# A change to a kernel

A Trainium2 kernel in raw Bass. Each change is traced through the code before it is run; then its result is given, and at the end why.

## The inputs

From the reference program:

~~~python
D_MODEL = 1024
BATCH = 1
SEQ = 256
DEPTH = 2
CHUNK = 64
PLE_DIM = 256
EPS = 1e-6
N_EVEN = (DEPTH + 1) // 2
N_ODD = DEPTH // 2
MIX_WIDTH = D_MODEL
A_HEADS = 8
A_HEAD_DIM = MIX_WIDTH // 2 // A_HEADS
A_WIDTH = A_HEADS * A_HEAD_DIM
GMLP_BLOCK = 128
B_WIDTH = MIX_WIDTH - A_WIDTH
CONV_W = 3
AB_IN = 2 * A_WIDTH + 3 * B_WIDTH
C_HEAD_DIM = 128
C_HEADS = D_MODEL // C_HEAD_DIM
C_WIDTH = C_HEADS * C_HEAD_DIM
D_FF = ((8 * D_MODEL // 3 + 127) // 128) * 128
N_EXPERTS = 8
TOP_K = 2
E_FF = 7 * D_MODEL // 2
kernel_name = "hybrid_gmlp_shortconv_hgrn2_moe_trunk"
_drawn_inputs = setup_inputs
def setup_inputs(seed: int = 0) -> dict:
    key = jax.random.key(seed)
    ks = iter(jax.random.split(key, 32))
    f32 = jnp.float32
    def nrm(shape, scale):
        return jax.random.normal(next(ks), shape, f32) * scale
    return {
        "x": nrm((BATCH, SEQ, D_MODEL), 1.0),
        "p": nrm((DEPTH, BATCH, SEQ, PLE_DIM), 1.0),
        "norm_g": 1.0 + nrm((DEPTH, 4, D_MODEL), 0.1),
        "w_in_ab": nrm((N_EVEN, D_MODEL, AB_IN), D_MODEL ** -0.5),
        "a_ln_g": 1.0 + nrm((N_EVEN, A_WIDTH), 0.1),
        "a_ln_b": nrm((N_EVEN, A_WIDTH), 0.1),
        "a_ws": nrm((N_EVEN, A_HEADS, GMLP_BLOCK, GMLP_BLOCK), GMLP_BLOCK ** -0.5),
        "a_bs": 1.0 + nrm((N_EVEN, A_HEADS, GMLP_BLOCK), 0.1),
        "b_conv": nrm((N_EVEN, CONV_W, B_WIDTH), CONV_W ** -0.5),
        "w_out_ab": nrm((N_EVEN, MIX_WIDTH, D_MODEL), MIX_WIDTH ** -0.5),
        "ffn_w_gu": nrm((N_EVEN, D_MODEL, 2 * D_FF), D_MODEL ** -0.5),
        "ffn_w_down": nrm((N_EVEN, D_FF, D_MODEL), D_FF ** -0.5),
        "w_in_c": nrm((N_ODD, D_MODEL, 4 * C_WIDTH), D_MODEL ** -0.5),
        "lb_param": nrm((DEPTH, C_WIDTH), 0.5),
        "c_onorm_g": 1.0 + nrm((N_ODD, C_WIDTH), 0.1),
        "w_out_c": nrm((N_ODD, C_WIDTH, D_MODEL), C_WIDTH ** -0.5),
        "w_router": nrm((N_ODD, D_MODEL, N_EXPERTS), D_MODEL ** -0.5),
        "b_router": nrm((N_ODD, N_EXPERTS), 0.01),
        "e_w_gu": nrm((N_ODD, N_EXPERTS, D_MODEL, 2 * E_FF), D_MODEL ** -0.5),
        "e_w_down": nrm((N_ODD, N_EXPERTS, E_FF, D_MODEL), E_FF ** -0.5),
        "ple_w_proj": nrm((DEPTH, PLE_DIM, D_MODEL), PLE_DIM ** -0.5),
        "ple_w_gate": nrm((DEPTH, D_MODEL, D_MODEL), D_MODEL ** -0.5),
    }
def setup_inputs(seed=0):
    import zlib
    import numpy as np
    out = dict(_drawn_inputs(seed))
    spreads = {}
    factors = {}
    for name, (base, spread) in spreads.items():
        noise = np.random.default_rng([zlib.crc32(name.encode()), seed]).standard_normal(out[name].shape)
        drawn = base * np.exp(spread * noise) if base else spread * noise
        out[name] = __import__('jax').numpy.asarray(drawn.astype(out[name].dtype))
    for name, factor in factors.items():
        out[name] = (out[name] * factor).astype(out[name].dtype)
    return out
~~~

## The kernel

This version passes the check below. Parts that the changes do not touch are left out, as marked.

~~~python
from contextlib import ExitStack
import concourse.bass as bass
from concourse import mybir
ALU = mybir.AluOpType
ACT = mybir.ActivationFunctionType
AXX = mybir.AxisListType.X
F32 = mybir.dt.float32
F32R = mybir.dt.float32r
BF16 = mybir.dt.bfloat16
I32 = mybir.dt.int32
U8 = mybir.dt.uint8
P = 128
RING = 6
# ... lines 14 to 16 left out
N = 512
EPS = 1e-6
V_N00, V_N02, V_N10, V_N12, V_LB0, V_LB1, V_ABS, V_CONV, V_ON, V_COLS = 0, 8, 16, 24, 32, 40, 48, 56, 68, 76
def trunk(nc, x_d, pT_d, columns_d, norm_g, w_in_ab, a_ln_g, a_ln_b, wsT_d, w_out_ab, ffn_w_gu,
# ... lines 21 to 26 left out
    FF = ffn_w_down.shape[1]
    FB = FF // 256
    E = e_w_down.shape[1]
    EF = e_w_down.shape[2]
    EU = EF // N
    ITEM = 6 * EU
    CAP = 96
    MAIN = 4 * CAP
    XTRA = T * P * 2 // (CAP + 1)
    assert 3 * CAP >= T * P
    ITEMS = E + XTRA
# ... lines 38 to 43 left out
    G_PLE0 = G_FFN + 3 * FB
    G_INC = G_PLE0 + 5
    G_OUTC = G_INC + 16
    G_MOE = G_OUTC + 4
    assert G_MOE % RING == 0 and ITEM % RING == 0 and G_MOE % RAW == 0
    with ExitStack() as ctx:
# ... lines 50 to 54 left out
        w_hi = sb("w_hi", [P, RING, GW], F32R)
        w_lo = sb("w_lo", [P, RING, GW], F32R)
# ... lines 57 to 63 left out
        he = sb("he", [P, MAIN])
        SC = sb("SC", [P, 9 * 1024 + 8])
        ident = sb("ident", [P, P])
        ident16 = sb("ident16", [P, P], BF16)
        ones = sb("ones", [P, P], BF16)
        before = sb("before", [P, P], BF16)
# ... lines 70 to 73 left out
        junk = sb("junk", [P, T * D], BF16)
# ... lines 75 to 86 left out
        PS = ctx.enter_context(nc.psum_tensor("PS", [P, 8, N], F32))
# ... lines 88 to 103 left out
        PAIRS = (FB - 3) // 2 - 1
# ... lines 105 to 109 left out
        hh = junk[:, :].bitcast(F32)[:, N:2 * N]
        selT = junk[:, :].bitcast(F32).rearrange("p (t n) -> p t n", t=T)[:, :, MAIN:N]
# ... lines 112 to 152 left out
        raw_full = [(sem(f"raw_full{i}a"), sem(f"raw_full{i}b")) for i in range(RING)]
        hi_done, lo_done, used = sem("hi_done"), sem("lo_done"), sem("used")
# ... lines 155 to 173 left out
        silu_done, h_ready, cur_step = sem("silu_done"), sem("h_ready"), sem("cur_step")
        hT_psum, hT_act, hT_ready = sem("hT_psum"), sem("hT_act"), sem("hT_ready")
# ... lines 176 to 200 left out
        def raw_slot(g):
            return g % RAW if g < G_MOE else g % RING
# ... lines 203 to 205 left out
        def raw_count(g, turns):
            if g < G_MOE:
                return turns * (16 * RING // RAW) + 16 * (g // RAW + 1)
            return turns * 16 + 16 * ((g - G_MOE) // RING + 1 + (G_MOE // RAW if g % RING < RAW else 0))
# ... lines 210 to 233 left out
        def _(sp):
            def load(g, src, turns=0, first=False):
                back = RAW if g < G_MOE or first else RING
                for s in range(2):
                    part = slice(s * HW, (s + 1) * HW)
                    if g >= RAW:
                        free = lo_done if g < G_MOE or first else used
                        sp.wait_ge(free, turns * 2 * RING + (2 * (g - back) + s + 1))
# ... lines 242 to 261 left out
            with sp.Fori(0, (FB - 1) // 2) as it:
# ... lines 263 to 265 left out
            load_down(G_PLE0 - 1, FB - 1)
# ... lines 267 to 283 left out
            def unit_gu(g, e, u, turns, first=False):
                for q in range(4):
                    if first and q == RAW:
                        sp.wait_ge(o_ready, T)
                    src = e_w_gu[bass.ds(e, 1), bass.ds(u * 4 + q, 1), :, :]
                    load(g + q, src.rearrange("e g p n -> p (e g n)"), turns, first and q < RAW)
            def unit_down(g, e, u, turns):
                for j in range(2):
                    for s in range(2):
                        src = dn[bass.ds(e, 1), bass.ds(u * (N * D) + (2 * j + s) * P * D, P * D)]
                        sp.wait_ge(used, turns * 2 * RING + (2 * (g + j - RING) + s + 1))
                        sp.dma_start(raw_part(g + j, s), src.rearrange("e (p m) -> p (e m)", p=P)).then_inc(
                            raw_full[raw_slot(g + j)][s], 16)
            def load_item(i, e, following):
                with sp.Fori(0, EU - 1) as u:
                    unit_gu(G_MOE + 4, e, u + 1, i * EU + u)
                    unit_down(G_MOE + 8, e, u, i * EU + u)
                if following is not None:
                    unit_gu(G_MOE + ITEM - 2, following, 0, i * EU)
                    unit_down(G_MOE + ITEM + 2, e, EU - 1, i * EU)
                else:
                    unit_down(G_MOE + ITEM - 2, e, EU - 1, i * EU)
                    load_proj(1, G_MOE + ITEM, i * EU)
# ... lines 307 to 311 left out
            last_item = sp.value_load(itab[0:1, 0:1], min_val=E - 1, max_val=ITEMS - 1)
            with sp.If(last_item > E - 1):
                with sp.Fori(E - 1, last_item) as i:
# ... lines 315 to 317 left out
            e = sp.value_load(itab[0:1, bass.ds(last_item - (E - 2), 1)], min_val=0, max_val=E - 1)
            load_item(last_item, e, None)
            load_gate(1, G_MOE + 1, last_item * EU + EU)
# ... lines 321 to 327 left out
        def _(pool):
# ... lines 329 to 333 left out
            step(pool.memset(ident[:, :], 0.0))
            step(pool.affine_select(out=ident[:, :], in_=ident[:, :], compare_op=ALU.not_equal, fill=1.0, base=0,
# ... lines 336 to 403 left out
            last_item = pool.value_load(itab[0:1, 0:1], min_val=E - 1, max_val=ITEMS - 1)
            with pool.Fori(1, last_item) as i:
                fetch_rows(i)
                write_rows(i)
            write_rows(last_item)
            pool.wait_ge(rows_written, last_item * 16 + 16)
            pool.wait_ge(gat_done, last_item * 2 + 4)
# ... lines 411 to 413 left out
            pool.wait_ge(used, last_item * (EU * 2 * RING) + (2 * (G_MOE + ITEM - 4)))
# ... lines 415 to 419 left out
        def _(pe):
            def split_matmul(out, a_hi, a_lo, b_hi, b_lo, start, stop):
                pe.matmul(out, a_hi, b_hi, start=start, stop=False, skip_group_check=True)
                pe.matmul(out, a_lo, b_hi, start=False, stop=False, skip_group_check=True)
                return pe.matmul(out, a_hi, b_lo, start=False, stop=stop, skip_group_check=True)
            banks_of = ((0, 1), (2, 3), (4, 5), (6, 7), (4, 6), (5, 7), (4, 1), (5, 2))
            OUT, OUT_FINAL = 4, 6
            def part(g, s, t, pair, h, first, last):
                for j in (2 * s, 2 * s + 1):
                    r = slice(j * N, (j + 1) * N)
                    tok = slice(t * P, (t + 1) * P)
                    m = split_matmul(PS[:, banks_of[pair][t], :], xT_hi[:, HK * h + j, tok], xT_lo[:, HK * h + j, tok],
                                     w_hi[:, g % RING, r], w_lo[:, g % RING, r],
                                     first and j == 0, last and j == HK - 1)
                return m
            def half_granule(g, pair, h, first, last, turns=0):
                for s in range(2):
                    pe.wait_ge(lo_done, turns * 2 * RING + (2 * g + s + 1))
                    for t in range(T):
                        m = part(g, s, t, pair, h, first, last)
                    m.then_inc(used, 1)
            def seg(g, pair, h, t, first, last, ready=None, closing=False, turns=0):
                if ready is not None:
                    pe.wait_ge(xT_ready, 2 * (ready + t) + h + 1)
                for s in range(2):
                    if t == 0:
                        pe.wait_ge(lo_done, turns * 2 * RING + (2 * g + s + 1))
                    m = part(g, s, t, pair, h, first, last)
                    if t == T - 1:
                        m.then_inc(used, 1)
# ... lines 450 to 452 left out
            def tile_by_tile(granules, ready, turn=(), closing=False, turns=0):
                for t in range(T):
                    for g, pair, h, first, last in granules:
                        if g == granules[-1][0] and t < len(turn):
                            turn[t]()
                        seg(g, pair, h, t, first, last, ready, closing and last, turns)
            def turn_half(src, t, b, final=False):
                for j in range(HK):
                    kt = HK * b + j
                    m = pe.transpose(PS[:, tile_bank(t, final) + b, j * P:(j + 1) * P], src[:, t, kt * P:(kt + 1) * P],
                                     ident[:, :])
# ... lines 464 to 472 left out
            def warm(n):
                for _ in range(n):
                    pe.matmul(PS[:, 2, :], zeros[:, 0:P], zeros[:, :], start=True, stop=True, skip_group_check=True)
            def hold(n, bank):
                for _ in range(n):
                    pe.matmul(PS[:, bank, :], zeros[:, 0:P], zeros[:, :], start=False, stop=True, skip_group_check=True)
# ... lines 479 to 490 left out
            for k in range(HK):
                for t in range(T):
                    c = (k % 2) * SEQ + t * P
                    m = pe.transpose(PS[:, 2 + k // 2, c:c + P], xb[:, t, k * P:(k + 1) * P], ident[:, :])
# ... lines 495 to 498 left out
            for k in range(HK):
                for t in range(T):
                    c = (k % 2) * SEQ + t * P
                    m = pe.transpose(PS[:, 4 + k // 2, c:c + P], bg[:, t, k * P:(k + 1) * P], ident[:, :])
# ... lines 503 to 507 left out
            for h in range(AH):
                o = PS[:, 2 + h // 4, (h % 4) * P:(h % 4 + 1) * P].rearrange("p (t d) -> p t d", t=T)
                m = pe.matmul(o, wsT[:, h, :], vc[:, :, h * AD:(h + 1) * AD], start=True, stop=True,
                              skip_group_check=True)
# ... lines 512 to 516 left out
            for k in range(HK):
                for t in range(T):
                    c = (k % 2) * SEQ + t * P
                    m = pe.transpose(PS[:, k // 2, c:c + P], ya[:, t, k * P:(k + 1) * P], ident[:, :])
# ... lines 521 to 532 left out
            def ffn_turn(n, b):
                pe.wait_ge(h_ready, n)
                hv = hh.rearrange("p (t q r) -> p t r q", t=T, r=2)
                for r in range(2):
                    for t in range(T):
                        c = (r * T + t) * P
                        m = pe.transpose(PS[:, 2 * (b % 2), c:c + P], hv[:, t, r, :], ident[:, :])
                m.then_inc(hT_psum, 1)
            def down_part(g, r, c, t, start, stop, turned=hT_views):
                w = slice(r * D + c * N, r * D + (c + 1) * N)
                return split_matmul(PS[:, 4 + 2 * t + c, :], turned[0][:, r * T + t, :], turned[1][:, r * T + t, :],
                                    w_hi[:, g % RING, w], w_lo[:, g % RING, w], start, stop)
            def down_half(g, r, turns=0, first=False):
                pe.wait_ge(lo_done, turns * 2 * RING + (2 * g + r + 1))
                for c in range(2):
                    for t in range(T):
                        m = down_part(g, r, c, t, first and r == 0, False)
                m.then_inc(used, 1)
            def ffn_down(g, n, turns=0, first=False):
                pe.wait_ge(hT_ready, n)
                for r in range(2):
                    down_half(g, r, turns, first)
            def ffn_last(g, n):
                pe.wait_ge(hT_ready, n)
                pe.wait_ge(lo_done, 2 * g + 2)
                for t in range(T):
                    for c in range(2):
                        for r in range(2):
                            m = down_part(g, r, c, t, False, r == 1, hT_last)
                            if t == T - 1 and c == 1:
                                m.then_inc(used, 1)
# ... lines 564 to 591 left out
            pe.wait_ge(hT_ready, FB - 1)
            down_half(G_FFN + 13, 0, PAIRS)
            ffn_turn(FB, 4)
            down_half(G_FFN + 13, 1, PAIRS)
            ffn_last(G_PLE0 - 1, FB)
            def proj_half(layer, g, kk, turns=0, counts=(1, 1)):
                pe.wait_ge(lo_done, turns * 2 * RING + (2 * g + kk + 1))
                for c in range(2):
                    for t in range(T):
                        a_hi, a_lo = (v[:, kk * T + t, :] for v in pT_split[layer])
                        w = slice(kk * D + c * N, kk * D + (c + 1) * N)
                        m = split_matmul(PS[:, embed_banks[layer][2 * c + t], :], a_hi, a_lo,
                                         w_hi[:, g % RING, w], w_lo[:, g % RING, w], kk == 0, kk == 1)
                if counts[kk]:
                    m.then_inc(used, counts[kk])
# ... lines 607 to 620 left out
            def proj_part(n, s):
# ... lines 622 to 625 left out
                m.then_inc(used, 1)
            def proj_quarter(n, s, t):
# ... lines 628 to 631 left out
                if t == T - 1:
                    m.then_inc(used, 1)
            def turn_heads(src, signal):
                for hd in range(HEADS):
                    for t in range(T):
                        c = (hd % 2) * SEQ + t * P
                        m = pe.transpose(PS[:, 4 + hd // 2, c:c + P], src[:, t, hd * P:(hd + 1) * P], ident[:, :])
                    if hd % 2:
                        m.then_inc(signal, 1)
            def level(n):
                pe.wait_ge(qk_ready, n + 1)
                for hd in range(HEADS):
                    for t in range(T):
                        if n == 0:
                            for a in range(0, P, 32):
                                c = (hd * T + t) * 32
                                strip = slice(t * P + a, t * P + a + 32)
                                m = pe.matmul(PS[a:a + 32, 4, c:c + 32], kT[:, hd, strip], qT[:, hd, strip],
                                              start=True, stop=True, skip_group_check=True)
                        elif n == 7:
                            c = (hd % 4 * T + t) * (P // 2)
                            half = slice(t * P, t * P + P // 2)
                            m = pe.matmul(PS[0:P // 2, level_bank(7) + hd // 4, c:c + P // 2], kT[:, hd, half],
                                          qT[:, hd, t * P + P // 2:(t + 1) * P], start=True, stop=True,
                                          skip_group_check=True)
                        elif n == 6:
                            for m_ in range(2):
                                a = m_ * (P // 2)
                                c = (hd % 4 * T + t) * (P // 2) + m_ * 32
                                m = pe.matmul(PS[a:a + 32, level_bank(6) + hd // 4, c:c + 32],
                                              kT[:, hd, t * P + a:t * P + a + 32],
                                              qT[:, hd, t * P + a + 32:t * P + a + 64], start=True, stop=True,
                                              skip_group_check=True)
                        else:
                            w = 2 ** (n - 1)
                            for a in range(0, P, 32):
                                c = (hd % 4 * T + t) * (P // 2) + a // 2
                                strip = slice(t * P + a, t * P + a + 32)
                                m = pe.matmul(PS[a:a + 32, level_bank(n) + hd // 4, c:c + 16].rearrange(
# ... lines 671 to 673 left out
                                              start=True, stop=True, skip_group_check=True)
# ... lines 675 to 711 left out
            def weigh_values(t):
                pe.wait_ge(attn_ready, t + 1)
                for hd in range(HEADS):
                    o = PS[:, o_bank(t) + hd // 4, (hd % 4) * P:(hd % 4 + 1) * P]
                    m = pe.matmul(o, attn[:, hd, t, :], iv[:, t, hd * HD:(hd + 1) * HD], start=True, stop=(t == 0),
                                  skip_group_check=True)
                    if t == 1:
                        m = pe.matmul(o, attx[:, hd, :], iv[:, 0, hd * HD:(hd + 1) * HD], start=False, stop=True,
                                      skip_group_check=True)
# ... lines 721 to 725 left out
            for hd in range(HEADS):
                m = pe.matmul(PS[:, 6 + hd // 4, (hd % 4) * P:(hd % 4 + 1) * P], kT[:, hd, 0:P], qT[:, hd, P:SEQ],
                              start=True, stop=True, skip_group_check=True)
# ... lines 729 to 742 left out
            for t in range(T):
# ... lines 744 to 747 left out
                for k in range(KT):
# ... lines 749 to 752 left out
                    m = pe.matmul(PS[:, 0, t * E:(t + 1) * E], x_cols[:, t, k, :], wr[:, k, :],
                                  start=(k == 0), stop=(k == KT - 1), skip_group_check=True)
# ... lines 755 to 758 left out
            pe.matmul(PS[:, 1, 0:E], before[:, :], chosen[:, 0, :], start=True, stop=True, skip_group_check=True)
            pe.matmul(PS[:, 1, E:2 * E], before[:, :], chosen[:, 1, :], start=True, stop=False, skip_group_check=True)
            pe.matmul(PS[:, 1, E:2 * E], ones[:, :], chosen[:, 0, :], start=False, stop=True,
                      skip_group_check=True).then_inc(cnt_done, 1)
            pe.matmul(PS[:, 4, 0:E], ones[:, :], chosen[:, 0, :], start=True, stop=False, skip_group_check=True)
            pe.matmul(PS[:, 4, 0:E], ones[:, :], chosen[:, 1, :], start=False, stop=True,
                      skip_group_check=True).then_inc(total_done, 1)
            def gather(quarter):
                for k in (2 * quarter, 2 * quarter + 1):
                    for t in range(T):
                        m = pe.matmul(PS[:, GATHERED[quarter], (k % 2) * P:(k % 2) * P + CAP], xn[:, t, k * P:(k + 1) * P],
                                      sel[:, t, 0:CAP], start=(t == 0), stop=(t == T - 1), skip_group_check=True)
                m.then_inc(gat_done, 1)
            def turn_sel():
                for t in range(T):
                    m = pe.matmul(PS[0:CAP, 3, t * P:(t + 1) * P], sel16[:, t, 0:CAP], ident16[:, :], start=True, stop=True,
                                  skip_group_check=True)
                m.then_inc(tsel_psum, 1)
            def turn_xg(n):
                pe.wait_ge(x_rows, n * 16)
                for k in range(KT):
                    m = pe.transpose(PS[:, 6 + k // HK, (k % HK) * P:(k % HK) * P + CAP], xg_rows[0:CAP, k * P:(k + 1) * P],
                                     ident[0:CAP, 0:CAP])
                    if k % HK == HK - 1:
                        m.then_inc(gat_done, 1)
            def turn_rows():
                for t in range(T):
                    for a in range(2):
                        for c in range(0, CAP, 32):
                            m = pe.matmul(PS[c:c + 32, 3, 0:2], sel16[:, t, c:c + 32], pick[:, t, a, :],
                                          start=(t == 0 and a == 0), stop=(t == T - 1 and a == 1), skip_group_check=True)
                m.then_inc(rows_psum, 1)
            def strips(bank, tokens, w, start, stop):
                for k in range(CAP // 32):
                    pe.matmul(PS[CAP:P, bank, k * P:(k + 1) * P], tokens[k], w[:, MAIN:N], start=start and k == 0, stop=stop,
                              skip_group_check=True)
                    m = pe.matmul(PS[32 * k:32 * (k + 1), bank, 0:MAIN], tokens[k], w[:, 0:MAIN], start=start, stop=stop,
                                  skip_group_check=True)
                return m
            def landed(g, s, turns):
                pe.wait_ge(raw_full[raw_slot(g)][s], raw_count(g, turns))
            def unit_gu(g, turns, sides=(0, 1), quarters=False):
                for side in sides:
                    for k in range(KT):
                        h, j = k // HK, k % HK
                        if quarters and j % 2 == 0:
                            pe.wait_ge((xg_act, xg_ready)[j // 2], h + 1)
                        granule = g + 2 * side + h
                        if j % 2 == 0:
                            landed(granule, j // 2, turns)
                        m = strips(side, [xe[:, k, c:c + 32] for c in range(0, CAP, 32)],
# ... lines 810 to 822 stand in the diff
                    tokens = [he[:, b * P + a:b * P + a + 32] for a in range(0, CAP, 32)]
                else:
                    tokens = [he[:, k * P + CAP:(k + 1) * P] for k in range(3)]
                return strips(4 + c, tokens, raw_part(g + j, r)[:, c * N:(c + 1) * N], start, stop)
            def unit_down(g, n, turns, first=False):
                pe.wait_ge(hT_ready, n)
                for j in range(2):
                    for r in range(2):
                        landed(g + j, r, turns)
                        for c in range(2):
                            m = down_round(g, j, r, c, first and j == 0 and r == 0, True)
                        m.then_inc(used, 1)
            def last_down(g, n, turns):
                pe.wait_ge(hT_ready, n)
                for j, r, c in ((0, 0, 0), (0, 0, 1), (0, 1, 0), (0, 1, 1), (1, 0, 0), (1, 1, 0), (1, 0, 1), (1, 1, 1)):
                    if c == 0:
                        landed(g + j, r, turns)
                    m = down_round(g, j, r, c, False, j == 1 and r == 1)
                    if c == 1:
                        m.then_inc(used, 1)
                    elif j == 1 and r == 1:
                        m.then_inc(y_half, 1)
            def item(i, last, first=False):
# ... lines 846 to 871 stand in the diff
                    pe.wait_ge(selT_ready, 1)
                    last_down(G_MOE + ITEM - 2, i * EU + (FB + EU), i * EU)
            warm(3)
            pe.wait_ge(xn_ready, T)
            pe.wait_ge(sel_ready, 1)
            for quarter in range(4):
                gather(quarter)
            unit_gu(G_MOE, 0, (0,), True)
            pe.wait_ge(sel_ready, 2)
            turn_rows()
            unit_gu(G_MOE, 0, (1,))
            item(0, False, True)
            pe.wait_ge(table_ready, 1)
            last_item = pe.value_load(itab[0:1, 0:1], min_val=E - 1, max_val=ITEMS - 1)
            with pe.Fori(1, last_item) as i:
                item(i, False)
            item(last_item, True)
            def scatter(t, c):
                pe.matmul(PS[:, (4, 1)[t] + c, :], selT[0:CAP, t, :], ye[0:CAP, c * N:(c + 1) * N], start=True, stop=True,
                          skip_group_check=True).then_inc(sc_done, 1)
            for c in range(2):
                pe.wait_ge(ye_act, c + 1)
                pe.wait_ge(ye_rest, c + 1)
                scatter(0, c)
            proj_half(1, G_MOE, 1, 0, (0, 2))
            for c in range(2):
                scatter(1, c)
            turn_x(4, 0, True)
# ... lines 900 to 906 left out
        def _(act):
            def hi(g, turns=0):
                for s in range(2):
                    part = slice(s * HW, (s + 1) * HW)
                    if g >= RING:
                        act.wait_ge(used, turns * 2 * RING + (2 * (g - RING) + s + 1))
                    act.wait_ge(raw_full[raw_slot(g)][s], raw_count(g, turns))
                    act.activation(w_hi[:, g % RING, part], raw_part(g, s), ACT.Copy).then_inc(hi_done, 1)
            def product(g, turns=0):
                act.wait_ge(used, turns * 2 * RING + 2 * g)
# ... lines 917 to 919 left out
            def xT_half(t, n, v, b, final=False):
                act.wait_ge(xT_psum, 2 * T * n + 2 * t + b + 1)
                if v is None:
                    act.activation(xT_hi[:, HK * b:HK * (b + 1), t * P:(t + 1) * P],
                                   PS[:, tile_bank(t, final) + b, :].rearrange("p (k c) -> p k c", k=HK),
                                   ACT.Copy).then_inc(xT_act, 1)
                    return
                for j in range(HK):
                    kt, src = HK * b + j, PS[:, tile_bank(t, final) + b, j * P:(j + 1) * P]
                    m = act.activation(xT_hi[:, kt, t * P:(t + 1) * P], src, ACT.Copy,
# ... lines 930 to 953 left out
            act.activation(sg[:, 0:1], ones[:, 0:1], ACT.Copy)
# ... lines 955 to 962 left out
            for k in range(KT):
                m = act.activation(wr[:, k, :], wr[:, k, :], ACT.Copy, scale=vcol[:, V_N12 + k:V_N12 + k + 1])
# ... lines 965 to 972 left out
            by_tile(xb, PS[:, 2:4, :], ACT.Copy, 0, xb_ready)
            his(9, 12)
            product(G_AB + 8)
            by_tile(bg, PS[:, 6:8, :], ACT.Copy, 0, bg_ready)
            act.wait_ge(cT_psum, 1)
            act.activation(cT[:, :, 2:SEQ + 2], PS[:, 2:4, :].rearrange("p b (k s) -> p (b k) s", k=2),
                           ACT.Copy).then_inc(cT_ready, 1)
# ... lines 980 to 982 left out
            act.activation(xT_hi[:, HK:KT, :], ybT, ACT.Copy).then_inc(yb_act, 1)
# ... lines 984 to 987 left out
            act.activation(xT_hi[:, 0:HK, :], PS[:, 0:2, :].rearrange("p b (k s) -> p (b k) s", k=2),
                           ACT.Copy).then_inc(ya_act, 1)
# ... lines 990 to 1007 left out
            def hT(n, b):
                act.wait_ge(hT_psum, n)
                act.activation(hT_hi[:, :], PS[:, b, :], ACT.Copy).then_inc(hT_act, 1)
# ... lines 1011 to 1037 left out
            hT(FB - 1, 2)
            ffn_block(1, PAIRS)
            act.wait_ge(hT_psum, FB)
            act.activation(hT_last[0], PS[:, 0, :].rearrange("p (k c) -> p k c", k=HK), ACT.Copy).then_inc(hT_act, 1)
            def pT(n):
                act.wait_ge(p_full, 16 * n)
                act.activation(pT_split[n - 1][0], pT_in.rearrange("p (k c) -> p k c", c=P), ACT.Copy).then_inc(pT_act, 1)
# ... lines 1045 to 1074 left out
            by_tile(f_nat[:, :, 0:N], PS[:, 0:2, :], ACT.Copy, 2, f_evac)
            his(59, 61)
            product(G_INC + 4)
            by_tile(f_nat[:, :, N:D], PS[:, 2:4, :], ACT.Copy, 2, f_evac)
            his(61, 62)
            product(G_INC + 6)
            by_tile(q_nat[:, :, 0:N], PS[:, 0:2, :], ACT.Copy, 2, q_evac)
# ... lines 1082 to 1087 left out
            by_tile(q_nat[:, :, N:D], PS[:, 2:4, :], ACT.Copy, 2, q_evac)
# ... lines 1089 to 1095 left out
            by_tile(iv[:, :, 0:N], PS[:, 0:2, :], ACT.Copy, 2, i_evac)
            hi(67)
            product(G_INC + 12)
            by_tile(iv[:, :, N:D], PS[:, 2:4, :], ACT.Copy, 2, i_evac)
            act.wait_ge(at_done, 6)
            act.wait_ge(met, 1)
            for a in range(0, P, 32):
                c = a // 2
                m = act.activation(attn[a:a + 16, :, :, a + 16:a + 32].rearrange("p h t n -> p (h t) n"),
                                   PS[a:a + 16, level_bank(5):level_bank(5) + 2, :].rearrange(
                                       "p b (g n) -> p (b g) n", n=P // 2)[:, :, c:c + 16], ACT.Copy)
# ... lines 1107 to 1109 left out
            for a in range(0, P, P // 2):
                c = a // 2
                act.activation(attn[a:a + 32, :, :, a + 32:a + 64].rearrange("p h t n -> p (h t) n"),
                               PS[a:a + 32, level_bank(6):level_bank(6) + 2, :].rearrange(
                                   "p b (g n) -> p (b g) n", n=P // 2)[:, :, c:c + 32], ACT.Copy)
            act.wait_ge(at_done, 8)
            act.activation(attn[0:P // 2, :, :, P // 2:P].rearrange("p h t n -> p (h t) n"),
                           PS[0:P // 2, level_bank(7):level_bank(7) + 2, :].rearrange("p b (g n) -> p (b g) n", n=P // 2),
                           ACT.Copy).then_inc(attn_ready, 1)
# ... lines 1119 to 1138 left out
            def x_columns(t):
                act.wait_ge(xT_psum, 2 * T * 5 + 2 * t + 2)
                act.activation(x_cols[:, t, HK:KT, :],
                               PS[:, tile_bank(t, False) + 1, :].rearrange("p (k c) -> p k c", k=HK), ACT.Copy).then_inc(columns_by_act, 1)
            def scale_x(t):
                act.wait_ge(rstd_ready, 3 * T + t + 1)
                act.activation(xn[:, t, :], x[:, t, :], ACT.Copy, scale=rstd(3, t)).then_inc(xn_ready, 1)
            for c in range(2):
                act.wait_ge(y_half, Y_OUTC + c + 1)
                square_psum(0, c)
            square_half(0, 0)
            square_half(0, 1)
            x_columns(0)
            for c in range(2):
                product(G_OUTC + 2 + 2 * c)
                square_psum(1, c)
            scale_x(0)
            square_half(1, 0)
            square_half(1, 1)
            x_columns(1)
            scale_x(1)
            for quarter in (0, 2):
                act.wait_ge(gat_done, quarter + 1)
                for k in (2 * quarter, 2 * quarter + 1):
                    m = act.activation(xe[:, k, :], PS[:, GATHERED[quarter], (k % 2) * P:(k % 2) * P + CAP], ACT.Copy,
                                       scale=vcol[:, V_N12 + k:V_N12 + k + 1])
                m.then_inc(xg_act, 1)
            act.wait_ge(lg_max, 1)
            act.activation(rt[:, 2 * E:4 * E], rt[:, 4 * E:6 * E], ACT.Exp).then_inc(lg_exp, 1)
            def xg(n):
                act.wait_ge(gat_done, n * 2 + 1)
                for k in range(HK):
                    m = act.activation(xe[:, k, :], PS[:, 6, k * P:k * P + CAP], ACT.Copy,
                                       scale=vcol[:, V_N12 + k:V_N12 + k + 1])
# ... lines 1173 to 1181 stand in the diff
                    act.wait_ge(raw_full[j][s], raw_count(G_MOE + j, turns))
                    act.activation(w_hi[:, j, part], raw_part(G_MOE + j, s), ACT.Copy).then_inc(hi_done, 1)
            act.activation(wr[:, 0, 0:1], ones[:, 0:1], ACT.Silu)
            def output(g, turns):
                product(g, turns)
                halves = yo.rearrange("p (c n) -> p c n", c=2)
                act.activation(halves[0:CAP, :, 0:MAIN], PS[0:CAP, 4:6, 0:MAIN], ACT.Copy)
                for k in range(3):
                    m = act.activation(halves[32 * k:32 * (k + 1), :, MAIN:N], PS[CAP:P, 4:6, k * P:(k + 1) * P], ACT.Copy)
                m.then_inc(y_evac, 1)
            def item(i, last, first=False):
                product(G_MOE + 2, i * EU)
                unit_silu()
                if not first:
# ... lines 1196 to 1202 stand in the diff
                                   ACT.Copy).then_inc(selT_ready, 1)
                def unit(u, end):
                    product(G_MOE + 8, i * EU + u)
                    unit_silu()
                    if last and end is None:
                        pT(2)
                        hi_tail(0, i * EU + EU)
                    if end:
# ... lines 1211 to 1217 stand in the diff
                    act.wait_ge(rank_ready, 1)
                    act.wait_ge(y_loaded, 32)
                    for t in range(T):
                        act.activation(acc[:, t, :], acc[:, t, :], ACT.Copy, scale=by_rank[:, 0, t:t + 1]).then_inc(acc_scaled, 1)
                unit(EU - 2, None if last else True)
            item(0, False, True)
            act.wait_ge(table_ready, 1)
            last_item = act.value_load(itab[0:1, 0:1], min_val=E - 1, max_val=ITEMS - 1)
            with act.Fori(1, last_item) as i:
                item(i, False)
            item(last_item, True)
            ended = last_item * EU + EU
            for j in (1, 2, 3):
                hi_tail(j, ended)
            act.wait_ge(lo_done, 2 * G_MOE + 2)
            for c in range(2):
                if c == 0:
                    act.wait_ge(y_half, Y_MOE + 1)
                else:
                    product(G_MOE, ended)
                act.activation(ye[0:CAP, c * N:c * N + MAIN], PS[0:CAP, 4 + c, 0:MAIN], ACT.Copy).then_inc(ye_act, 1)
            def square_acc(t):
                for c in range(2):
                    act.wait_ge(acc_done, T + 2 * t + c + 1)
                    square_y(t, c, acc[:, t, c * N:(c + 1) * N])
            square_acc(0)
            hi_tail(4, ended)
# ... lines 1245 to 1257 left out
        def _(dve):
# ... lines 1259 to 1267 left out
            def lo_half(g, s, turns=0):
                part = slice(s * HW, (s + 1) * HW)
                dve.wait_ge(hi_done, turns * 2 * RING + (2 * g + s + 1))
                dve.tensor_tensor(w_lo[:, g % RING, part], raw_part(g, s), w_hi[:, g % RING, part].bitcast(F32),
# ... lines 1272 to 1314 left out
            def xT_half(t, n, v, b, final=False):
                dve.wait_ge(xT_act, 2 * T * (5 if final else n) + 2 * t + b + 1)
                if v is None:
# ... lines 1318 to 1358 left out
            emit(dve.tensor_copy(ident16[:, :], ident[:, :]))
# ... lines 1360 to 1380 left out
            dve.wait_ge(used, 2 * (G_AB + 6))
# ... lines 1382 to 1436 left out
            for c in range(2):
                dve.wait_ge(used, 2 * (G_OUT + 3 + c))
# ... lines 1439 to 1447 left out
            def hidden(n, b):
                dve.wait_ge(silu_done, n)
                for t in range(T):
                    cols = slice(t * 256, (t + 1) * 256)
                    m = dve.scalar_tensor_tensor(out=hh[:, cols], in0=PS[:, 2 * (b % 2) + t, 256:512], scalar=rstd(1, t),
                                                 in1=sg[:, cols], op0=ALU.mult, op1=ALU.mult)
                m.then_inc(h_ready, 1)
            def hT(n, b):
                dve.wait_ge(hT_act, n)
                dve.tensor_tensor(hT_lo[:, :], PS[:, b, :], hT_hi[:, :].bitcast(F32), ALU.subtract).then_inc(hT_ready, 1)
# ... lines 1458 to 1478 left out
            hT(FB - 1, 2)
            ffn_block(1, PAIRS)
            dve.wait_ge(hT_act, FB)
            dve.tensor_tensor(hT_last[1], PS[:, 0, :].rearrange("p (k c) -> p k c", k=HK), hT_last[0].bitcast(F32),
                              ALU.subtract).then_inc(hT_ready, 1)
# ... lines 1484 to 1504 left out
            dve.wait_ge(used, 2 * G_PLE0)
# ... lines 1506 to 1547 left out
            def meet_diagonal():
                for a in range(0, P, 32):
                    square = ident[a:a + 32, a:a + 32].unsqueeze(1).broadcast_to([32, T * HEADS, 32])
# ... lines 1551 to 1629 left out
            for c in range(2):
                dve.wait_ge(used, 2 * (G_OUTC + 2 + 2 * c))
# ... lines 1632 to 1678 left out
                                          vcol[:, V_N12 + k:V_N12 + k + 1], None, ALU.mult)
                m.then_inc(xg_ready, 1)
            emit(dve.tensor_copy(tab[0][:, :, 1:E + 1], slot.rearrange(tE, t=T)))
            emit(dve.memset(pick[:, :, 1, 1:2], 0.0))
            emit(dve.tensor_copy(pick[:, :, 0, 1:2], marks[:, 1:1 + T].unsqueeze(2)))
            rows, row_ranks = row[:, :, 1:E + 1], row_rank[:, :, 1:E + 1]
            emit(dve.tensor_scalar(row_ranks, rank.rearrange(tE, t=T), -2.0, float(SEQ), ALU.add, ALU.mult))
            step(dve.scalar_tensor_tensor(out=rows, in0=slot.rearrange(tE, t=T), scalar=-1.0,
                                          in1=marks[:, 1:1 + T].unsqueeze(2).broadcast_to([P, T, E]),
                                          op0=ALU.mult, op1=ALU.add))
            def select(col):
                dve.tensor_copy(pick[:, :, 0, 0:1], row[:, :, bass.ds(col, 1)])
                dve.tensor_copy(pick[:, :, 1, 0:1], row_rank[:, :, bass.ds(col, 1)])
                dve.tensor_copy(cur[:, 0, :].unsqueeze(2), tab[0][:, :, bass.ds(col, 1)]).then_inc(cur_step, 1)
            def compare():
                for t in range(T):
                    m = dve.tensor_scalar(sel16[:, t, 0:CAP], iota_c[:, 0:CAP], cur[:, 0, t:t + 1], None, ALU.is_equal)
                m.then_inc(sel_ready, 1)
            def xg(n):
                dve.wait_ge(gat_done, n * 2 + 2)
                for j in range(HK):
                    k = HK + j
                    m = dve.tensor_scalar(xe[:, k, :], PS[:, 7, j * P:j * P + CAP], vcol[:, V_N12 + k:V_N12 + k + 1], None,
                                          ALU.mult)
                m.then_inc(go_dve, 1)
            select(1)
            dve.wait_ge(cur_step, 1)
            compare()
# ... lines 1707 to 1712 stand in the diff
                    dve.wait_ge(hi_done, 2 * (G_MOE + j) + s + 1)
                    dve.tensor_tensor(w_lo[:, j, part], raw_part(G_MOE + j, s), w_hi[:, j, part].bitcast(F32),
                                      ALU.subtract).then_inc(lo_done, 1)
            def tables():
                dve.wait_ge(lg_exp, 1)
                step(dve.tensor_tensor(ex, ex, chosen, ALU.mult))
                step(dve.tensor_reduce(mx, ex.rearrange(tE, t=T), AXX, ALU.add))
                step(dve.reciprocal(mx, mx))
                step(dve.tensor_tensor(gates.rearrange(tE, t=T), ex.rearrange(tE, t=T), mx.unsqueeze(2).broadcast_to([P, T, E]),
                                       ALU.mult))
                step(dve.tensor_copy(tab[1][:, :, 1:E + 1], gates.rearrange(tE, t=T)))
                head = rt[:, 368:368 + 2 + XTRA]
                whiches = [rt[:, a:a + XTRA * E].rearrange("p (j e) -> p j e", j=XTRA) for a in (192, 128)]
                which = whiches[0]
                named = moved_at[:, 0:XTRA * E].rearrange("p (j e) -> p j e", j=XTRA)
                moved = moved_at[:, 0:XTRA * T * E].rearrange("p (j t e) -> p j t e", j=XTRA, t=T)
                ordinal = [rt[:, 112 + k * XTRA:112 + (k + 1) * XTRA] for k in range(2)]
                every = [P, XTRA, T, E]
                for k in range(2):
                    step(dve.tensor_tensor(pair, later, by_col(overs[k]), ALU.mult))
                    step(dve.tensor_reduce(places[k], pair, AXX, ALU.add))
                    step(dve.tensor_reduce(head[:, k:k + 1], overs[k], AXX, ALU.add))
                step(dve.tensor_scalar(places[1], places[1], head[:, 0:1], None, ALU.add))
                step(dve.tensor_scalar(head[:, 0:1], head[:, 0:1], head[:, 1:2], float(E - 1), ALU.add, ALU.add))
                emit(dve.memset(head[:, 1:2], float(E - 1)))
                for k in range(2):
                    step(dve.tensor_tensor(whiches[k], places[k].unsqueeze(1).broadcast_to([P, XTRA, E]),
# ... lines 1740 to 1760 left out
            def rank_gates(last_item):
                dve.wait_ge(rows_psum, last_item + 1)
                dve.wait_ge(dst_ready, last_item + 1)
                emit(dve.tensor_copy(cur[:, 0, :].unsqueeze(2), tab[1][:, :, bass.ds(last_item + 1, 1)]))
# ... lines 1765 to 1768 left out
                dve.sem_inc(rank_ready, 1)
            def add_rows():
                for t in range(T):
                    dve.wait_ge(acc_scaled, t + 1)
                    dve.scalar_tensor_tensor(out=acc[:, t, :], in0=xn[:, t, :], scalar=by_rank[:, 1, t:t + 1],
                                             in1=acc[:, t, :], op0=ALU.mult, op1=ALU.add).then_inc(acc_done, 1)
                dve.wait_ge(acc_done, T)
            def next_rows(i):
                dve.wait_ge(rows_psum, i + 1)
                dve.wait_ge(dst_ready, i + 1)
                dve.tensor_scalar(held[0:CAP, :], PS[0:CAP, 3, 0:1], marks[0:CAP, 3:4], None, ALU.add).then_inc(rows_held, 1)
                select(i + 2)
                dve.wait_ge(cur_step, i + 2)
                compare()
            def item(i, last):
                if not last:
                    dve.wait_ge(rows_psum, i + 2)
                    dve.tensor_copy(origin[0:CAP, :], PS[0:CAP, 3, 1:2]).then_inc(src_ready, 1)
                def unit(u, end):
                    unit_hidden(i * EU + u + (FB + 2))
                    if last and end is None:
                        pT(2)
                        lo_tail(0)
                    if end:
                        xg(i + 2)
                    else:
                        dve.sem_inc(go_dve, 1)
                    if end:
# ... lines 1797 to 1802 stand in the diff
                    unit(u, False)
                if last:
                    add_rows()
                unit(EU - 2, None if last else True)
# ... lines 1807 to 1822 stand in the diff
                lo_tail(j)
            dve.wait_ge(lo_done, 2 * G_MOE + 2)
            for c in range(2):
                if c == 0:
                    dve.wait_ge(y_half, Y_MOE + 1)
                else:
                    dve.wait_ge(used, ended * 2 * RING + 2 * G_MOE)
                for k in range(3):
                    m = dve.tensor_copy(ye[32 * k:32 * (k + 1), c * N + MAIN:(c + 1) * N], PS[CAP:P, 4 + c, k * P:(k + 1) * P])
                m.then_inc(ye_rest, 1)
            def add_acc(t):
                for c in range(2):
                    dve.wait_ge(sc_done, 2 * t + c + 1)
                    part = acc[:, t, c * N:(c + 1) * N]
                    dve.scalar_tensor_tensor(out=part, in0=PS[:, (4, 1)[t] + c, :], scalar=cur[:, 0, t:t + 1], in1=part,
                                             op0=ALU.mult, op1=ALU.add).then_inc(acc_done, 1)
            def weigh_acc(t):
                for c in range(2):
                    dve.wait_ge(acc_done, T + 2 * t + c + 1)
                    weigh_y(t, c, 5, acc[:, t, c * N:(c + 1) * N])
            add_acc(0)
            weigh_acc(0)
            stats_y(3, 0)
            add_y(4, 0)
            add_acc(1)
            xT(0, 6, None, True)
            weigh_acc(1)
            stats_y(3, 1)
# ... lines 1851 to 1897 left out
~~~

## The check

Each version is built for the chip and then run in the instruction-level simulator with its race detector on. The run must end, and the outputs must be finite and agree with the reference within bounds. A version can fail by a data race, a semaphore race, a deadlock, NaN or inf, wrong values, a read of memory that it has not written, or a refusal by the build. The simulator fills memory that was never written with NaN and refuses most reads of bytes that still belong to an earlier tile.

## Change 1, to the kernel above

~~~diff
--- before.py
+++ after.py
@@ -810,13 +810,6 @@
                                    raw_part(granule, j // 2)[:, j % 2 * N:(j % 2 + 1) * N], k == 0, k == KT - 1)
                         if j % 2:
                             m.then_inc(used, 1)
-            def unit_turn(n):
-                pe.wait_ge(h_ready, n)
-                for b in range(3):
-                    for a in range(0, P, 32):
-                        m = pe.matmul(PS[a:a + 32, 2, b * P:(b + 1) * P], hh[:, b * P + a:b * P + a + 32], ident[:, :],
-                                      start=True, stop=True, skip_group_check=True)
-                m.then_inc(hT_psum, 1)
             def down_round(g, j, r, c, start, stop):
                 b = 2 * j + r
                 if b < 3:
@@ -846,26 +839,27 @@
                 if first:
                     pe.wait_ge(silu_done, FB + 1)
                     unit_gu(G_MOE + 4, 0, (0,))
-                    unit_turn(FB + 1)
                 else:
+                    pe.wait_ge(h_ready, i * EU + (FB + 1))
                     unit_gu(G_MOE + 4, i * EU, (0,))
                 if last:
                     turn_sel()
                 else:
                     pe.wait_ge(sel_ready, i + 3)
                     turn_rows()
+                if first:
+                    pe.wait_ge(h_ready, FB + 1)
                 unit_gu(G_MOE + 4, i * EU, (1,))
                 pe.wait_ge(y_evac, i + 1)
                 unit_down(G_MOE + 8, i * EU + (FB + 1), i * EU, True)
-                unit_turn(i * EU + (FB + 2))
                 if not last:
                     turn_xg(i + 1)
                 with pe.Fori(1, EU - 1 if last else EU) as u:
                     pe.wait_ge(go_act, i * EU + u)
                     pe.wait_ge(go_dve, i * EU + u)
+                    pe.wait_ge(h_ready, i * EU + u + (FB + 1))
                     unit_gu(G_MOE + 4, i * EU + u)
                     unit_down(G_MOE + 8, i * EU + u + (FB + 1), i * EU + u)
-                    unit_turn(i * EU + u + (FB + 2))
                 if last:
                     pe.wait_ge(pT_ready, 2)
                     proj_half(1, G_MOE, 0, 0, (0, 2))
@@ -1173,9 +1167,6 @@
                 m.then_inc(go_act, 1)
             def unit_silu():
                 act.activation(sg[:, 0:MAIN], PS[:, 0, 0:MAIN], ACT.Silu).then_inc(silu_done, 1)
-            def unit_hT(n):
-                act.wait_ge(hT_psum, n)
-                act.activation(he[:, :], PS[:, 2, 0:MAIN], ACT.Copy).then_inc(hT_ready, 1)
             def hi_tail(j, turns):
                 for s in range(2):
                     part = slice(s * HW, (s + 1) * HW)
@@ -1196,7 +1187,6 @@
                     act.sem_inc(go_act, 1)
                     act.wait_ge(rows_written, i * 16)
                 output(G_MOE + 4, i * EU)
-                unit_hT(i * EU + (FB + 1))
                 if last:
                     act.wait_ge(tsel_psum, 1)
                     act.activation(selT[0:CAP, :, :], PS[0:CAP, 3, 0:T * P].rearrange("p (t c) -> p t c", t=T),
@@ -1211,7 +1201,6 @@
                         xg(i + 2)
                     else:
                         act.sem_inc(go_act, 1)
-                    unit_hT(i * EU + u + (FB + 2))
                 with act.Fori(0, EU - 2) as u:
                     unit(u, False)
                 if last:
@@ -1707,6 +1696,15 @@
             def unit_hidden(n):
                 dve.wait_ge(silu_done, n)
                 dve.tensor_tensor(hh[:, 0:MAIN], sg[:, 0:MAIN], PS[:, 1, 0:MAIN], ALU.mult).then_inc(h_ready, 1)
+            def unit_turn(n, finished=None):
+                dve.wait_ge(h_ready, n)
+                if finished is not None:
+                    dve.wait_ge(used, finished)
+                for to in range(0, P, 32):
+                    for of in range(0, P, 32):
+                        m = dve.transpose(he[to:to + 32, :].rearrange("p (b c) -> p b c", c=P)[:, :, of:of + 32],
+                                          hh[of:of + 32, 0:MAIN].rearrange("p (b c) -> p b c", c=P)[:, :, to:to + 32])
+                m.then_inc(hT_ready, 1)
             def lo_tail(j):
                 for s in range(2):
                     part = slice(s * HW, (s + 1) * HW)
@@ -1797,6 +1795,7 @@
                         dve.wait_ge(rows_held, i + 1)
                         dve.wait_ge(rows_written, i * 16 + 16)
                         dve.tensor_copy(dst[0:CAP, :], held[0:CAP, :]).then_inc(dst_ready, 1)
+                    unit_turn(i * EU + u + (FB + 2), (i * EU + u) * (2 * RING) + 2 * (G_MOE + 10))
                 if last:
                     rank_gates(i)
                 with dve.Fori(0, EU - 2) as u:
@@ -1807,16 +1806,21 @@
                 if not last:
                     unit_hidden(i * EU + EU + (FB + 1))
                     dve.sem_inc(go_dve, 1)
+            def last_turn(i):
+                unit_turn(i * EU + (FB + 1), (i * EU - 1) * (2 * RING) + 2 * (G_MOE + 10))
             dve.wait_ge(used, 2 * (G_MOE + 4))
             unit_hidden(FB + 1)
             next_rows(0)
+            unit_turn(FB + 1)
             tables()
             item(0, False)
             dve.wait_ge(table_ready, 1)
             last_item = dve.value_load(itab[0:1, 0:1], min_val=E - 1, max_val=ITEMS - 1)
             with dve.Fori(1, last_item) as i:
                 next_rows(i)
+                last_turn(i)
                 item(i, False)
+            last_turn(last_item)
             item(last_item, True)
             ended = last_item * EU + EU
             for j in (1, 2, 3):
~~~

### Trace

1. Hunks in order.
- H1 (PE): `unit_turn` is removed, with its wait on `h_ready`, its matmuls into PS bank 2 and its `hT_psum` increment.
- H2 (PE `item`): the three `unit_turn` calls go. `h_ready` waits are added before the first `unit_gu`, before side 1 of the first item, and before the `unit_gu` in the loop.
- H3 to H5 (ACT): `unit_hT` and its two calls are removed. It copied bank 2 into `he` and incremented `hT_ready`.
- H6 (DVE): a new `unit_turn` waits on `h_ready` and `used`, runs 16 `dve.transpose` from `hh` to `he`, and increments `hT_ready`.
- H7 (DVE `unit`): calls it with `finished`.
- H8 (DVE): adds `last_turn` and a first `unit_turn(FB + 1)`.

2. Constants. E_FF = 3584, so EU = 7 and ITEM = 42. D_FF = 2816, so FB = 11. MAIN = 384, RING = 6. Write G for G_MOE.

3. Values and shapes. The old matmul gave out[a+i, b·128+p] = hh[p, b·128+a+i]. The new one writes he[to+i, b, of+j] from hh[of+j, b, to+i], which is the same map if each 32×32 block is transposed on its own. Both operands are [32, 3, 32] fp32 in SBUF and start at partitions 0, 32, 64 or 96. The Trainium skill, "VectorE: DVE Perf Modes", gives the DVE transpose as 32×32 blocks with SBUF output. Each instruction has one input, so the two-input quadrant hang does not apply. Whether the builder accepts the 3-D form with different start quadrants is not shown in the printed lines. The 16 (to, of) pairs cover all 128×384 elements of `he`, each once.

4. `h_ready` counts. The FFN leaves 11. DVE gives 12 before item 0. `unit(u)` gives 7i+u+13 for u = 0..5, and the tail gives 7i+19, which is the next item's 7(i+1)+12. PE waits for 7i+12 at the item start and 7i+u+12 in trip u. Trip u=1 of item 0 waits for 13, from DVE `unit(0)`. Trip u=6 waits for 18, from `unit(5)`. These waits keep `unit_gu` from overwriting banks 0 and 1 before `unit_hidden` has read bank 1 and the Silu has read bank 0. For the first item, side 0 waits on `silu_done >= 12` and side 1 on `h_ready >= 12`. The bank protection of the old PE wait is carried over.

5. `hT_ready` counts. The FFN leaves 11 and `unit_turn(FB + 1)` gives 12. Item 0 units give 13..18, `last_turn(1)` gives 19, item 1 gives 20..25. PE `unit_down` waits for 7i+12, then 7i+u+12. For the last item it waits up to 7i+17 in the loop and 7i+18 in `last_down`, given by `unit(EU - 2)`. Producer and consumer numbers agree.

6. Can a transpose overwrite `he` while the previous down matmuls still read it? The first MoE `unit_gu` takes `used` from 2G to 2G+8. Each turn adds 8 for `unit_gu` and 4 for `unit_down`, so the down of turn τ ends at 12τ+2G+20.
- In `unit(u)`, finished = 12(7i+u)+2G+20, the end of the down of turn 7i+u. That down read version 7i+u+12, the one being replaced.
- In `last_turn(i)`, finished = 12(7i−1)+2G+20, the end of trip u=6 of item i−1.
Each increment sits on the last matmul of a round, and the Trainium skill, "TensorE: Matmul & The Clock Gate", states that matmuls complete in program order. The first turn has no earlier MoE reader. This hazard closes.

7. Deadlock. `unit_turn` in `unit(u)` needs the PE down of turn 7i+u. That down needs the previous `hT_ready`, `y_evac` and its weights, besides the waits ahead of it on PE, such as `go_act`, `go_dve` and `h_ready`. The `go_dve` increment is issued before `unit_turn`. `last_turn(i)` follows `next_rows(i)`, which needs `rows_psum >= i+1` from `turn_rows` in PE item i−1. PE item i waits for `sel_ready >= i+3` and `hT_ready`, both produced without PE passing that point. At the start, PE `sel_ready >= 3` comes from `next_rows(0)`, which precedes the new turn. No cycle appears.

8. Can `unit_hidden` overwrite `hh` while the transposes still read it? Previously the PE turn sat ahead of the next `unit_gu`, and the chain `used` → `silu_done` → `unit_hidden` ordered the write after the read. Now both are on DVE. Trip 0: the transposes of version 13 increment `hT_ready` to 13. The next `unit_hidden(14)` waits only for `silu_done >= 14`, which follows PE's `unit_gu` in trip u=1. That `unit_gu` waits for `go_*` and `h_ready >= 13`, and comes before PE's `hT_ready >= 13` wait. No semaphore chain joins the last transpose to the write, so only DVE queue order remains. The DVE queue is strict FIFO, and a later write cannot pass the reads of an earlier instruction that has already streamed its input; the stale-data warning on the DVE page concerns read-after-write. The read-after-write here, `unit_hidden` then transposes, is closed by `dve.wait_ge(h_ready, n)`. This write-after-read remains the least guarded new access.

9. Does `selT` overlap `hh`? `hh` is fp32 columns 512..1023 of `junk`. `junk` holds 2048 bf16, or 1024 fp32, so `selT` is columns 384..511 and 896..1023. The transposes read `hh[:, 0:MAIN]`, columns 512..895, which is disjoint from both. All 128 partitions of that range are written by `unit_hidden` before the first read.

10. Waits lost with ACT `unit_hT`: the `hT_psum` wait only. `sg` is written by the next Silu after `product`, hence after a `unit_gu` that waited for `h_ready`, hence after `unit_hidden` read `sg`. `hT_psum` has no MoE waiter left. Bank 2 is later written by `scatter(1, 1)`, and its reader in `unit_hT` is gone. The ACT start of item i is `product(G+2, 7i)`, at 84i+2G+4. The ACT reads of bank 3 (`selT`) and banks 4 and 5 (`output`) keep their own waits.

11. `turn_xg(i + 1)` loses the preceding `h_ready >= 7i+13` wait. It writes banks 6 and 7, last read by ACT and DVE `xg` of the previous item. Those reads increment `go_act` and `go_dve`, which PE waited for in trip u=6 of item i−1. For item 0, the gathered banks were drained behind `xg_act` and `xg_ready` in the first `unit_gu`. `xg_rows` is covered by `x_rows`. The bank hazard is closed by those waits.

12. Weighing. The counts match, the `he` hazards are closed by `finished` and `hT_ready`, and no cycle was found. The riskiest new access is the rewrite of `hh` by `unit_hidden` after the transposes, which rests on DVE FIFO order alone; the overwrite of `he` is closed by `dve.wait_ge(used, finished)`. Next comes a refusal or a different blocking of the 3-D cross-quadrant `dve.transpose`. The forecast is a pass, with a race report on `hh` and a build refusal as the main alternatives.

Verdict before the run: it passes the check (chance of passing: 57 in 100).

### Result

The version failed with a data race.

~~~text
RaceCondition: Single-core race (core 0)
WRITE(junk) without proper synchronization with prior op READ(junk) which is DVE instruction #533, but this WRITE is only synchronized with DVE instructions through #532.
Prior Instruction I-7290 : DVE StreamTranspose wait:S[used]>=R[DVE_tmp_7287] out=[dt.float32@he_set:[[384, 32], [128, 3], [1, 32]]] in=[dt.float32@junk_set+512:[[1024, 32], [128, 3], [1, 32]]] 
Current Instruction I-7282 : DVE TensorTensor wait:S[silu_done]>=R[DVE_tmp_7279] out=[dt.float32@junk_set+512:[[1024, 128], [1, 384]]] in=[dt.float32@junk_set:[[1024, 128], [1, 384]], dt.float32@PS_set+512:[[4096, 128], [1, 384]]] op=AluOpType.mult  update:S[h_ready]++1
~~~

## Trying a fix

Step 8 found this fault. Current I-7282 is the TensorTensor of `unit_hidden`, writing `hh` on `silu_done` alone; prior I-7290, DVE #533, is a StreamTranspose of `unit_turn` reading it. Synchronization reaches only #532, and queue order does not close the gap. `hT_ready >= n - 1` supplies it.

~~~diff
--- before.py
+++ after.py
@@ -1695,4 +1695,5 @@
             compare()
             def unit_hidden(n):
+                dve.wait_ge(hT_ready, n - 1)
                 dve.wait_ge(silu_done, n)
                 dve.tensor_tensor(hh[:, 0:MAIN], sg[:, 0:MAIN], PS[:, 1, 0:MAIN], ALU.mult).then_inc(h_ready, 1)
~~~

The first call waits for 11, left by the FFN. Each later call waits for the count given by the preceding `unit_turn` or `last_turn`, including the tail, which waits for 7i+18 from `unit(EU - 2)`. Those turns stand earlier in the DVE stream, so no cycle is added. The remaining risk is a second race, in left-out lines or over the lost `unit_turn` waits on PE, that this one hid. Chance of passing: 82 in 100.

The patched version passed the check.

The pass confirms that ordering `unit_hidden` behind the preceding turn removes the reported race, and that no second fault stops the check; the patched version was not run on a chip. The patch cures the fault and keeps the whole change. The first call's wait for 11 adds no order. Waiting on `hT_ready >= n` at the end of `unit_turn` would also serve.

## Why change 1 failed

The deciding rule comes from the message: a DVE write must be synchronized with an earlier DVE read. Before the change, PE's `unit_turn` read `hh` ahead of the next `unit_gu`, so `used` and `silu_done` ordered the write.

Chip harm is unsettled: the Trainium skill, "VectorE: DVE Perf Modes", measures stale same-engine read-after-write. By its model of held instructions, `unit_hidden`, starting in quadrant 0 after a last transpose in quadrant 3, would wait for the earlier ones.

The trace in hindsight. Step 8 wrote "No semaphore chain joins the last transpose to the write", then closed the pair with "a later write cannot pass the reads of an earlier instruction that has already streamed its input". That condition was assumed: strict FIFO issue was taken for completion of the reads, and the check does not accept queue order here. That the page's warning concerns read-after-write does not make a write-after-read safe. The step's own sentence showed an unordered pair, and step 12 should have forecast the race.

The counts of steps 2, 4, 5, 6 and 9 hold on recount. In step 10, `scatter(1, 1)` does write bank 2 (1 + 1). The doubt of step 3 is settled for the build and simulator: the 3-D `dve.transpose` stands in the patched version, which passed.

To carry over. When a buffer's reader moves onto the engine that also rewrites the buffer, look for a chain of semaphores, directly or through another engine, from the last read's completion to a wait before the rewrite. In raw Bass this race detector does not accept DVE queue order for write-after-read.
